# Expert MLP hidden transpose moved from the TensorEngine to the VectorEngine, with the expert weight layout and hand-offs reworked to match

A Trainium2 kernel in raw Bass, reviewed for correctness before it was run.

## The reference

~~~python
import math
import jax
import jax.numpy as jnp
from jax import lax
import numpy as np
D_MODEL = 1024
BATCH = 1
SEQ = 256
DEPTH = 2
ATTN_HEADS = 8
HEAD_DIM = 64
ATTN_WIDTH = ATTN_HEADS * HEAD_DIM
CONV_WIDTH = D_MODEL - ATTN_WIDTH
CONV_K = 3
ROPE_DIM = HEAD_DIM // 4
ROPE_THETA = 500000.0
DILATED_PAIRS = ((128, 1), (512, 4), (2048, 16))
SSM_GROUP = 16
SSM_GROUPS = D_MODEL // SSM_GROUP
SSM_STATE = 64
D_FF = ((8 * D_MODEL // 3 + 255) // 256) * 256
N_EXPERTS = 8
TOP_K = 2
D_FF_EXPERT = 7 * D_MODEL // 2
RMS_EPS = 1e-6
N_EVEN = (DEPTH + 1) // 2
N_ODD = DEPTH // 2
EVEN_SPLITS = (ATTN_WIDTH, 2 * ATTN_WIDTH, 3 * ATTN_WIDTH,
               3 * ATTN_WIDTH + CONV_WIDTH, 3 * ATTN_WIDTH + 2 * CONV_WIDTH)
kernel_name = 'hybrid_dilated_conv_s5_moe_trunk'
def _rmsnorm_f32(x, g):
    xf = x.astype(jnp.float32)
    return xf * lax.rsqrt(jnp.mean(xf * xf, axis=-1, keepdims=True) + RMS_EPS) * g.astype(jnp.float32)
def _ada_norm(x, g, shift, scale):
    y = _rmsnorm_f32(x, g) * (1.0 + scale[:, None, :].astype(jnp.float32)) + shift[:, None, :].astype(jnp.float32)
    return y.astype(x.dtype)
def _rope_tables(positions, dtype):
    inv = ROPE_THETA ** (-jnp.arange(0, ROPE_DIM, 2, dtype=jnp.float32) / ROPE_DIM)
    ang = positions.astype(jnp.float32)[..., None] * inv
    return jnp.cos(ang)[:, :, None, :].astype(dtype), jnp.sin(ang)[:, :, None, :].astype(dtype)
def _partial_rope(t, cos, sin):
    half = ROPE_DIM // 2
    t1 = t[..., :half]
    t2 = t[..., half:ROPE_DIM]
    return jnp.concatenate([t1 * cos - t2 * sin, t2 * cos + t1 * sin, t[..., ROPE_DIM:]], axis=-1)
def _dilated_branch(q, k, v, window, dil):
    bsz, seq, nh, hd = q.shape
    blk = window // dil
    span = blk * dil
    s_pad = -(-seq // span) * span
    nb = s_pad // span
    def to_blocks(t):
        t = jnp.pad(t, ((0, 0), (0, s_pad - seq), (0, 0), (0, 0)))
        return t.reshape(bsz, nb, blk, dil, nh, hd)
    def with_prev(t):
        prev = jnp.pad(t[:, :-1], ((0, 0), (1, 0), (0, 0), (0, 0), (0, 0), (0, 0)))
        return jnp.concatenate([prev, t], axis=2)
    qb = to_blocks(q)
    kc = with_prev(to_blocks(k))
    vc = with_prev(to_blocks(v)).astype(jnp.float32)
    s = jnp.einsum('bnqrhe,bnkrhe->bnrhqk', qb, kc).astype(jnp.float32)
    qi = jnp.arange(blk)[:, None]
    kj = jnp.arange(2 * blk)[None, :]
    dist = blk + qi - kj
    band = (dist >= 0) & (dist <= window // dil)
    has_prev = (jnp.arange(nb)[:, None, None] > 0) | (kj[None] >= blk)
    mask = band[None] & has_prev
    s = jnp.where(mask[:, None, None], s, -jnp.inf)
    m = jnp.max(s, axis=-1, keepdims=True)
    p = jnp.exp(s - m)
    l = jnp.sum(p, axis=-1)
    o = jnp.einsum('bnrhqk,bnkrhe->bnqrhe', p, vc)
    l_t = jnp.transpose(l, (0, 1, 4, 2, 3))
    lse = jnp.transpose(m[..., 0], (0, 1, 4, 2, 3)) + jnp.log(l_t)
    o = (o / l_t[..., None]).reshape(bsz, s_pad, nh, hd)[:, :seq]
    lse = lse.reshape(bsz, s_pad, nh)[:, :seq]
    return o, lse
def _even_mixer(h, cos, sin, w_in, conv_w, w_out):
    bsz, seq, _ = h.shape
    proj = h @ w_in
    q, k, v, b_gate, c_gate, xin = jnp.split(proj, EVEN_SPLITS, axis=-1)
    q = _partial_rope(q.reshape(bsz, seq, ATTN_HEADS, HEAD_DIM), cos, sin) * (HEAD_DIM ** -0.5)
    k = _partial_rope(k.reshape(bsz, seq, ATTN_HEADS, HEAD_DIM), cos, sin)
    v = v.reshape(bsz, seq, ATTN_HEADS, HEAD_DIM)
    outs, lses = zip(*[_dilated_branch(q, k, v, w, d) for (w, d) in DILATED_PAIRS])
    wts = jax.nn.softmax(jnp.stack(lses, axis=0), axis=0)
    a_out = jnp.sum(wts[..., None] * jnp.stack(outs, axis=0), axis=0)
    a_out = a_out.astype(h.dtype).reshape(bsz, seq, ATTN_WIDTH)
    u = c_gate * xin
    conv = lax.conv_general_dilated(u, conv_w[:, None, :], window_strides=(1,),
                                    padding=((CONV_K - 1, 0),),
                                    dimension_numbers=('NWC', 'WIO', 'NWC'),
                                    feature_group_count=CONV_WIDTH)
    b_out = b_gate * conv
    return jnp.concatenate([a_out, b_out], axis=-1) @ w_out
def _diag_scan(a_re, a_im, b_re, b_im):
    def combine(left, right):
        ar_l, ai_l, br_l, bi_l = left
        ar_r, ai_r, br_r, bi_r = right
        return (ar_r * ar_l - ai_r * ai_l,
                ar_r * ai_l + ai_r * ar_l,
                ar_r * br_l - ai_r * bi_l + br_r,
                ar_r * bi_l + ai_r * br_l + bi_r)
    _, _, x_re, x_im = lax.associative_scan(combine, (a_re, a_im, b_re, b_im), axis=0)
    return x_re, x_im
def _s5_mixer(h, a_re, a_im, log_step, b_re, b_im, c_re, c_im, d_skip, glu_w, glu_b):
    bsz, seq, d = h.shape
    f32 = jnp.float32
    hf = h.astype(f32)
    u = hf.reshape(bsz, seq, SSM_GROUPS, SSM_GROUP)
    a_re = a_re.astype(f32)
    a_im = a_im.astype(f32)
    dt = jnp.exp(log_step.astype(f32))[:, None]
    mag = jnp.exp(a_re * dt)
    abar_re = mag * jnp.cos(a_im * dt)
    abar_im = mag * jnp.sin(a_im * dt)
    den = a_re * a_re + a_im * a_im
    nr = abar_re - 1.0
    f_re = (nr * a_re + abar_im * a_im) / den
    f_im = (abar_im * a_re - nr * a_im) / den
    b_re = b_re.astype(f32)
    b_im = b_im.astype(f32)
    bb_re = f_re[..., None] * b_re - f_im[..., None] * b_im
    bb_im = f_re[..., None] * b_im + f_im[..., None] * b_re
    bu_re = jnp.einsum('gpc,bsgc->bsgp', bb_re, u)
    bu_im = jnp.einsum('gpc,bsgc->bsgp', bb_im, u)
    a_seq_re = jnp.broadcast_to(abar_re, (seq, SSM_GROUPS, SSM_STATE))
    a_seq_im = jnp.broadcast_to(abar_im, (seq, SSM_GROUPS, SSM_STATE))
    x_re, x_im = jax.vmap(_diag_scan, in_axes=(None, None, 0, 0))(a_seq_re, a_seq_im, bu_re, bu_im)
    y = (jnp.einsum('gcp,bsgp->bsgc', c_re.astype(f32), x_re)
         - jnp.einsum('gcp,bsgp->bsgc', c_im.astype(f32), x_im))
    y = y.reshape(bsz, seq, d) + d_skip.astype(f32) * hf
    g = jax.nn.gelu(y).astype(h.dtype)
    val, gate = jnp.split(g @ glu_w + glu_b, 2, axis=-1)
    return val * jax.nn.sigmoid(gate)
def _swiglu(h, w_gate, w_up, w_down):
    return (jax.nn.silu(h @ w_gate) * (h @ w_up)) @ w_down
def _moe_swiglu(h, router_w, router_b, w_gate, w_up, w_down):
    bsz, seq, d = h.shape
    hf = h.reshape(bsz * seq, d)
    logits = (hf @ router_w + router_b).astype(jnp.float32)
    probs = jax.nn.softmax(logits, axis=-1)
    top_p, top_i = lax.top_k(probs, TOP_K)
    top_p = top_p / jnp.sum(top_p, axis=-1, keepdims=True)
    gates = jnp.sum(jax.nn.one_hot(top_i, N_EXPERTS, dtype=jnp.float32) * top_p[..., None], axis=1)
    gates = gates.astype(h.dtype)
    out = jnp.zeros_like(hf)
    for e in range(N_EXPERTS):
        out = out + gates[:, e:e + 1] * _swiglu(hf, w_gate[e], w_up[e], w_down[e])
    return out.reshape(bsz, seq, d)
def setup_inputs(seed: int = 0) -> dict:
    key = jax.random.key(seed)
    ks = jax.random.split(key, 32)
    f32 = jnp.float32
    D = D_MODEL
    def nrm(k, shape, scale):
        return jax.random.normal(k, shape, f32) * scale
    x = nrm(ks[0], (BATCH, SEQ, D), 1.0)
    c = nrm(ks[1], (BATCH, D), 1.0)
    offs = jax.random.randint(ks[2], (BATCH, 1), 0, 1024, dtype=jnp.int32)
    positions = offs + jnp.arange(SEQ, dtype=jnp.int32)[None, :]
    mod_w = nrm(ks[3], (DEPTH, D, 6 * D), D ** -0.5)
    mod_b = nrm(ks[4], (DEPTH, 6 * D), 0.02)
    norm_mix_g = 1.0 + nrm(ks[5], (DEPTH, D), 0.02)
    norm_ffn_g = 1.0 + nrm(ks[6], (DEPTH, D), 0.02)
    ev_w_in = nrm(ks[7], (N_EVEN, D, 3 * ATTN_WIDTH + 3 * CONV_WIDTH), D ** -0.5)
    ev_conv_w = nrm(ks[8], (N_EVEN, CONV_K, CONV_WIDTH), CONV_K ** -0.5)
    ev_w_out = nrm(ks[9], (N_EVEN, D, D), D ** -0.5)
    ffn_w_gate = nrm(ks[10], (N_EVEN, D, D_FF), D ** -0.5)
    ffn_w_up = nrm(ks[11], (N_EVEN, D, D_FF), D ** -0.5)
    ffn_w_down = nrm(ks[12], (N_EVEN, D_FF, D), D_FF ** -0.5)
    n_idx = jnp.arange(SSM_STATE, dtype=f32)
    ssm_a_re = -0.5 + nrm(ks[13], (N_ODD, SSM_GROUPS, SSM_STATE), 0.01)
    ssm_a_im = math.pi * n_idx + nrm(ks[14], (N_ODD, SSM_GROUPS, SSM_STATE), 0.01)
    ssm_log_step = jax.random.uniform(ks[15], (N_ODD, SSM_GROUPS), f32, math.log(1e-3), math.log(1e-1))
    ssm_b_re = nrm(ks[16], (N_ODD, SSM_GROUPS, SSM_STATE, SSM_GROUP), (2 * SSM_GROUP) ** -0.5)
    ssm_b_im = nrm(ks[17], (N_ODD, SSM_GROUPS, SSM_STATE, SSM_GROUP), (2 * SSM_GROUP) ** -0.5)
    ssm_c_re = nrm(ks[18], (N_ODD, SSM_GROUPS, SSM_GROUP, SSM_STATE), SSM_STATE ** -0.5)
    ssm_c_im = nrm(ks[19], (N_ODD, SSM_GROUPS, SSM_GROUP, SSM_STATE), SSM_STATE ** -0.5)
    ssm_d = nrm(ks[20], (N_ODD, D), 1.0)
    glu_w = nrm(ks[21], (N_ODD, D, 2 * D), D ** -0.5)
    glu_b = nrm(ks[22], (N_ODD, 2 * D), 0.02)
    moe_router_w = nrm(ks[23], (N_ODD, D, N_EXPERTS), D ** -0.5)
    moe_router_b = nrm(ks[24], (N_ODD, N_EXPERTS), 0.01)
    moe_w_gate = nrm(ks[25], (N_ODD, N_EXPERTS, D, D_FF_EXPERT), D ** -0.5)
    moe_w_up = nrm(ks[26], (N_ODD, N_EXPERTS, D, D_FF_EXPERT), D ** -0.5)
    moe_w_down = nrm(ks[27], (N_ODD, N_EXPERTS, D_FF_EXPERT, D), D_FF_EXPERT ** -0.5)
    final_norm_g = 1.0 + nrm(ks[28], (D,), 0.02)
    return {'x': x, 'c': c, 'positions': positions, 'mod_w': mod_w, 'mod_b': mod_b,
            'norm_mix_g': norm_mix_g, 'norm_ffn_g': norm_ffn_g,
            'ev_w_in': ev_w_in, 'ev_conv_w': ev_conv_w, 'ev_w_out': ev_w_out,
            'ffn_w_gate': ffn_w_gate, 'ffn_w_up': ffn_w_up, 'ffn_w_down': ffn_w_down,
            'ssm_a_re': ssm_a_re, 'ssm_a_im': ssm_a_im, 'ssm_log_step': ssm_log_step,
            'ssm_b_re': ssm_b_re, 'ssm_b_im': ssm_b_im, 'ssm_c_re': ssm_c_re, 'ssm_c_im': ssm_c_im,
            'ssm_d': ssm_d, 'glu_w': glu_w, 'glu_b': glu_b,
            'moe_router_w': moe_router_w, 'moe_router_b': moe_router_b,
            'moe_w_gate': moe_w_gate, 'moe_w_up': moe_w_up, 'moe_w_down': moe_w_down,
            'final_norm_g': final_norm_g}
def reference(x, c, positions, mod_w, mod_b, norm_mix_g, norm_ffn_g,
              ev_w_in, ev_conv_w, ev_w_out, ffn_w_gate, ffn_w_up, ffn_w_down,
              ssm_a_re, ssm_a_im, ssm_log_step, ssm_b_re, ssm_b_im, ssm_c_re, ssm_c_im,
              ssm_d, glu_w, glu_b, moe_router_w, moe_router_b,
              moe_w_gate, moe_w_up, moe_w_down, final_norm_g):
    cos, sin = _rope_tables(positions, x.dtype)
    cond = jax.nn.silu(c)
    for layer in range(DEPTH):
        mod = cond @ mod_w[layer] + mod_b[layer]
        sh_m, sc_m, g_m, sh_f, sc_f, g_f = jnp.split(mod, 6, axis=-1)
        i = layer // 2
        h = _ada_norm(x, norm_mix_g[layer], sh_m, sc_m)
        if layer % 2 == 0:
            mix = _even_mixer(h, cos, sin, ev_w_in[i], ev_conv_w[i], ev_w_out[i])
        else:
            mix = _s5_mixer(h, ssm_a_re[i], ssm_a_im[i], ssm_log_step[i], ssm_b_re[i], ssm_b_im[i],
                            ssm_c_re[i], ssm_c_im[i], ssm_d[i], glu_w[i], glu_b[i])
        x = x + g_m[:, None, :] * mix
        h = _ada_norm(x, norm_ffn_g[layer], sh_f, sc_f)
        if layer % 2 == 0:
            ff = _swiglu(h, ffn_w_gate[i], ffn_w_up[i], ffn_w_down[i])
        else:
            ff = _moe_swiglu(h, moe_router_w[i], moe_router_b[i], moe_w_gate[i], moe_w_up[i], moe_w_down[i])
        x = x + g_f[:, None, :] * ff
    return _rmsnorm_f32(x, final_norm_g).astype(x.dtype)
_drawn_inputs = setup_inputs
def setup_inputs(seed=0):
    import zlib
    import numpy as np
    out = dict(_drawn_inputs(seed))
    spreads = {}
    factors = {'ssm_a_re': 8.0,
     'ssm_b_im': 3.741,
     'ssm_c_re': 2.792,
     'ssm_c_im': 2.976,
     'glu_b': 8.0,
     'moe_router_b': 2.781,
     'final_norm_g': 2.742}
    for name, (base, spread) in spreads.items():
        noise = np.random.default_rng([zlib.crc32(name.encode()), seed]).standard_normal(out[name].shape)
        drawn = base * np.exp(spread * noise) if base else spread * noise
        out[name] = jnp.asarray(drawn.astype(out[name].dtype))
    for name, factor in factors.items():
        out[name] = (out[name] * factor).astype(out[name].dtype)
    return out
~~~

## The kernel before

This version passed the check below.

Parts that the change does not touch are left out, as marked.

~~~python
from contextlib import ExitStack
import numpy as np
import concourse.bass as bass
from concourse import mybir
ALU = mybir.AluOpType
ACT = mybir.ActivationFunctionType
AX = mybir.AxisListType
F32 = mybir.dt.float32
I32 = mybir.dt.int32
P = 128
D = 1024
T = 256
NC = D // P
EPS = 1e-6
HEADS, HEAD = 8, 64
D_FF = 2816
D_FFE = 3584
EXPERTS = 8
FB = 256
FF_UNITS = D_FF // FB
ROUND = 512
ROUNDS = D_FFE // ROUND
BLK = 32
LEAST = 2
SLOT = 128
UPTO = [min(8 * (e + 1), 14 + 2 * e) if e else 8 for e in range(EXPERTS)]
MOST = UPTO[-1]
GATHERS = MOST * BLK // SLOT
GATHERED = [-(-n * BLK // SLOT) for n in UPTO]
GATHER_AT = [range(GATHERED[e - 1] if e else 0, GATHERED[e]) for e in range(EXPERTS)]
GU, DN = 4, 2
STEP = GU + DN
assert T <= 8 * BLK and MOST == 2 * T // BLK + LEAST * (EXPERTS - 2)
GROUPS, GCH, STATES = 64, 16, 64
LB = P // GCH
KB = T // LB
TILES = GROUPS * STATES // P
BATCHES = 4
BT = TILES // BATCHES
RING = 14
PIECE = 2048
W_IN, W_OUT, SSM, GLU = 12, 4, 3 * BATCHES, 8
MOD_GROUPS = 24
DENSE = 2 * MOD_GROUPS + W_IN + W_OUT + 3 * FF_UNITS
PRE = DENSE + SSM + GLU
C_ID, C_ROT, C_ONE, C_TRI, C_BIAS, C_IOTA, C_REV, C_INV = 0, 240, 368, 496, 624, 1008, 1136, 1152
C_EPS, C_QUAD = 1153, 1154
C_THR, C_E1, C_E32, C_SID = 1155, 1161, 1169, 1185
C_ALL = 1213
K_C, K_MODB, K_GAIN, K_CONV, K_D, K_GLUB, K_ARE, K_AIM, K_LS, K_RB, K_RW = 0, 8, 104, 144, 156, 164, 180, 212, 244, 276, 292
K_ALL = 356
MAGIC = 12582912.0
PI_LOW = 3.1415925
# ... lines 54 to 75 left out
PLAN = side_plan()
USE = {(kind, i, s): use for steps in PLAN.values() for kind, i, s, use in steps}
ROW_USES = [use for (kind, _, _), use in USE.items() if kind == "rows"]
# ... lines 79 to 91 left out
ORDER = stream_order()
AT = {key: n for n, key in enumerate(ORDER)}
assert len(ORDER) == DENSE
def trunk_kernel(nc, xt_in, pos_in, cols_in, consts_in, ssm_in, dense_in, expert_in, h_scr, y_scr, ssm_scr, out):
    ctx = ExitStack()
    with ctx:
        def sb(name, cols, dt=F32):
            return ctx.enter_context(nc.sbuf_tensor(name, [P, cols], dt))
        def sem(name):
            return ctx.enter_context(nc.semaphore(name))
        PS = ctx.enter_context(nc.psum_tensor("PS", [P, 8, 512], F32))
# ... lines 103 to 120 left out
        A, B, H = chunked(buf_a), chunked(buf_b[:, :]), chunked(buf_h)
# ... lines 122 to 132 left out
        o = 0
        def take(n):
            nonlocal o
            o += n
            assert o <= 10240
            return work[:, o - n:o]
        qT, kT, vT, bg = take(1024), take(1024), take(1024), take(1024)
        ub = take(4 * (T + 2)).rearrange("p (c t) -> p c t", c=4)
        sco, ptb = take(768), take(768)
        cosF, rtmp = take(288), take(512)
        sinF = take(288)
        ang, ang_k, sin_h = take(288), take(288), take(288)
        att_st = take(64)
        cond32 = take(NC * 32)
        mod_row = take(512)
        posi = take(T).bitcast(I32)
        s_cols = [take(TILES) for _ in range(15)]
        o = 0
        bsm, bt_out, ct_out, t_out = take(2048), take(2048), take(2048), take(2048)
        f_act, f_hid = take(512), take(1024)
        cz, kc = take(512), stat[:, :]
        o = 0
        ust, vbuf, zbuf, xz = take(2048), take(2048), take(2048), take(4096)
        y_sb = vbuf
        gT = zbuf.rearrange("p (c t) -> p c t", c=NC)
        sig = ust
        hg = arena[:, 0:MOST * 256]
        gts = arena[:, MOST * 256:2 * MOST * 256]
        h_tm, sel, places, spread = gts[:, 0:2048], gts[:, 2048:3840], gts[:, 3840:4736], gts[:, 4736:5760]
        o = 0
        def take(n):
            nonlocal o
            o += n
            assert o <= 2432
            return extra[:, o - n:o]
        hbuf, e_act_b, e_hid_b, hidT = take(256), take(256), take(256), take(SLOT)
        reps, gtmp = take(1024), take(256)
        r = [take(16) for _ in range(7)]
        r2 = [take(2) for _ in range(8)]
        over, nbs = take(48), [take(8) for _ in range(3)]
        slot_of = [take(2) for _ in range(2)]
        mod_bT = cols[:, K_MODB:K_MODB + 96]
        def gain(k):
            return cols[:, K_GAIN + 8 * k:K_GAIN + 8 * k + 8]
        def part(k, which):
# ... lines 178 to 185 left out
        ph_re, ph_im = [phasor[:, i * 1024:(i + 1) * 1024].rearrange("p (t k) -> p t k", k=KB) for i in range(2)]
        ring_full = [sem(f"ring_full{s}") for s in range(RING)]
        row_evac, mod_cols, cond_moved = sem("row_evac"), sem("mod_cols"), sem("cond_moved")
        piece_done = sem("piece_done")
        (cols_loaded, x_loaded, tables_loaded, ssm_loaded, dve_step,) = [sem(n) for n in "cols_loaded x_loaded tables_loaded ssm_loaded dve_step".split()]
        (act_step, pool_step, cond_exp, cond_ready, dt_ready,) = [sem(n) for n in "act_step pool_step cond_exp cond_ready dt_ready".split()]
        (decay_arg, mag_ready, angle_ready, sines_ready, powers_ready,) = [sem(n) for n in "decay_arg mag_ready angle_ready sines_ready powers_ready".split()]
        (reversed_ready, squares_ready, sumsq_ready, rms_ready, h_ready,) = [sem(n) for n in "reversed_ready squares_ready sumsq_ready rms_ready h_ready".split()]
        (x_updated, mod_taken, proj_act, proj_dve, rope_psum,) = [sem(n) for n in "x_updated mod_taken proj_act proj_dve rope_psum".split()]
        (rope_ready, u_padded, scores_ready, masked_ready, negmax_ready,) = [sem(n) for n in "rope_ready u_padded scores_ready masked_ready negmax_ready".split()]
        (exp_ready, probs_ready, pt_psum, pt_ready, pv_ready,) = [sem(n) for n in "exp_ready probs_ready pt_psum pt_ready pv_ready".split()]
        (attn_out, conv_out, gate_act, hid_ready, bsm_ready,) = [sem(n) for n in "attn_out conv_out gate_act hid_ready bsm_ready".split()]
        (ct_ready, cz_ready, param_psum, param_evac, bt_spilled,) = [sem(n) for n in "ct_ready cz_ready param_psum param_evac bt_spilled".split()]
        (ct_spilled, t_spilled, h_stored, u_loaded, v_ready,) = [sem(n) for n in "ct_spilled t_spilled h_stored u_loaded v_ready".split()]
        (z_im_ready, scan_ready, xs_re, xs_im, y_evac, xz_zeroed, y_sum) = [sem(n) for n in "z_im_ready scan_ready xs_re xs_im y_evac xz_zeroed y_sum".split()]
        (y_stored, y_loaded, yd_ready, gelu_ready, sig_ready,) = [sem(n) for n in "y_stored y_loaded yd_ready gelu_ready sig_ready".split()]
        (logits_ready, htm_psum, htm_ready, picked_ready, gap_ready,) = [sem(n) for n in "logits_ready htm_psum htm_ready picked_ready gap_ready".split()]
        (pick_exp, pos_ready, items_ready, places_ready, sel_ready,) = [sem(n) for n in "pick_exp pos_ready items_ready places_ready sel_ready".split()]
        (e_gather, hg_ready, spread_ready, spread_psum, reps_ready,) = [sem(n) for n in "e_gather hg_ready spread_ready spread_psum reps_ready".split()]
        (hbuf_ready, gu_done, silu_ready, e_hid, e_turned, hidT_ready,) = [sem(n) for n in "hbuf_ready gu_done silu_ready e_hid e_turned hidT_ready".split()]
        (down_done, acc_done, acc_zeroed, gts_zeroed, gate_part, gt_ready,) = [sem(n) for n in "down_done acc_done acc_zeroed gts_zeroed gate_part gt_ready".split()]
        (e_scat, e_x, final_ready, hid_all,) = [sem(n) for n in "e_scat e_x final_ready hid_all".split()]
        (out_stored,) = [sem(n) for n in "out_stored".split()]
        def slot(n):
            return ring[:, (n % RING) * PIECE:(n % RING + 1) * PIECE]
        def expert_at(rnd, e):
            return PRE + (rnd * EXPERTS + e) * STEP
        def blocks_upto(eng):
            return [eng.value_load(items[0:1, e:e + 1], min_val=LEAST * (e + 1), max_val=UPTO[e]) for e in range(EXPERTS)]
        block = ctx.enter_context(nc.Block())
        @block.sync
        def _(sp):
# ... lines 218 to 233 left out
            sp.wait_ge(items_ready, 1)
            upto = blocks_upto(sp)
            for n in range(PRE + RING, PRE + ROUNDS * EXPERTS * STEP):
                step, k = divmod(n - RING - PRE, STEP)
                rnd, e = divmod(step, EXPERTS)
                if k == 0:
                    sp.wait_ge(gu_done, upto[e] + upto[-1] * rnd)
                if k == GU:
                    sp.wait_ge(down_done, upto[e] + upto[-1] * rnd)
                sp.dma_start(slot(n), expert_in[n - PRE]).then_inc(ring_full[n % RING], 16)
        AT_BT, AT_T, AT_CT = DENSE, DENSE + BATCHES, DENSE + 2 * BATCHES
        AT_GLU = DENSE + SSM
        @block.tensor
        def _(pe):
# ... lines 248 to 293 left out
            def rope(s):
# ... lines 295 to 298 left out
                pe.matmul(PS[:, 3 + s % 2, :], rot, src[:, (s % 2) * 512:(s % 2 + 1) * 512], start=True,
                          stop=True).then_inc(rope_psum, 1)
            for w in range(W_IN):
                if w >= 2:
# ... lines 303 to 320 left out
            def score(h):
# ... lines 322 to 327 left out
                pe.matmul(PS[:, bank, 128:384], qT[r0:r0 + 64, ch + 128:ch + 256], kT[r0:r0 + 64, ch:ch + 256],
                          start=True, stop=True).then_inc(scores_ready, 1)
            def turn(h):
                pe.wait_ge(probs_ready, h + 1)
# ... lines 332 to 337 left out
            def attend(h):
# ... lines 339 to 345 left out
                pe.matmul(PS[r0:r0 + 64, bank, 128:256], vT[:, 512 + h * 64:512 + (h + 1) * 64], pt[:, 256:384],
                          start=False, stop=True, skip_group_check=True).then_inc(pv_ready, 1)
            pe.wait_ge(proj_act, 10)
            pe.wait_ge(proj_dve, 2)
# ... lines 350 to 487 left out
            for m in range(4):
                for i in range(4):
                    tt, c = (4 * m + i) // NC, (4 * m + i) % NC
                    mm = pe.transpose(PS[:, (6, 7, 0, 1)[m], i * P:(i + 1) * P], H[:, c, tt * P:(tt + 1) * P], ident)
                mm.then_inc(htm_psum, 1)
            pe.wait_ge(picked_ready, 1)
            M = r[5]
            pe.matmul(PS[:, 2, 0:8], tri, M[:, 0:8], start=True, stop=True)
            pe.matmul(PS[:, 2, 8:16], tri, M[:, 8:16], start=True, stop=False)
            pe.matmul(PS[:, 2, 8:16], ones, M[:, 0:8], start=False, stop=True)
            pe.matmul(PS[:, 2, 16:24], ones, M[:, 0:8], start=True, stop=False)
            pe.matmul(PS[:, 2, 16:24], ones, M[:, 8:16], start=False, stop=True).then_inc(pos_ready, 1)
            def gather(g):
                pe.wait_ge(sel_ready, g + 1)
# ... lines 502 to 504 left out
                for c in range(NC):
                    for tt in range(2):
                        mm = pe.matmul(PS[:, bank + c // 4, (c % 4) * SLOT:(c % 4 + 1) * SLOT],
                                       h_tm[:, tt * D + c * P:tt * D + (c + 1) * P],
                                       sel[:, tt * MOST * BLK + g * SLOT:tt * MOST * BLK + (g + 1) * SLOT], start=(tt == 0), stop=(tt == 1))
                mm.then_inc(e_gather, 1)
            def spread_turn():
                pe.wait_ge(spread_ready, 1)
                pe.wait_ge(hg_ready, 4)
                for k in range(8):
                    mm = pe.transpose(PS[:, 4 + k // 4, (k % 4) * P:(k % 4 + 1) * P], spread[:, k * P:(k + 1) * P], ident)
                mm.then_inc(spread_psum, 1)
            def turn_hid():
                for i in range(2):
                    mm = pe.transpose(PS[:, 2, i * 64:(i + 1) * 64], e_hid_b[64:128, i * P:(i + 1) * P], ident[64:128, 64:128])
                mm.then_inc(e_turned, 1)
            def gate_up(at, before, fresh):
                for c in range(NC):
                    if fresh and c % 2 == 0:
                        n = at + c // 2
                        pe.wait_ge(ring_full[n % RING], 16 * (n // RING + 1))
                    w = slot(at + c // 2)[:, (c % 2) * 1024:(c % 2 + 1) * 1024]
                    for q in range(4):
                        mm = pe.matmul(PS[32 * q:32 * q + 32, 0, 0:256], hbuf[:, c * BLK:(c + 1) * BLK],
                                       w[:, q * 256:(q + 1) * 256], start=(c == 0), stop=(c == NC - 1))
                    if before and c == 3:
                        turn_hid()
                mm.then_inc(gu_done, 1)
            def e_down(at):
                for ch in range(4):
                    w = slot(at + GU + ch // 2)[:, (ch % 2) * D:(ch % 2 + 1) * D]
                    for q in range(4):
                        mm = pe.matmul(PS[32 * q:32 * q + 32, 1, 0:256], hidT[:, ch * BLK:(ch + 1) * BLK],
                                       w[:, q * 256:(q + 1) * 256], start=(ch == 0), stop=(ch == 3))
                mm.then_inc(down_done, 1)
            pe.wait_ge(htm_ready, 4)
            gather(0)
            gather(1)
            pe.wait_ge(items_ready, 1)
            upto = blocks_upto(pe)
            for rnd in range(ROUNDS):
                for e in range(EXPERTS):
                    at = expert_at(rnd, e)
                    if rnd == 0 and e:
                        for g in GATHER_AT[e]:
                            gather(g)
                        if e == 3:
                            spread_turn()
                    if rnd == 0 and e == 0:
                        pe.wait_ge(hbuf_ready, 1)
                        gate_up(at, False, True)
                    else:
                        first = upto[-1] * rnd + upto[e - 1] if e else upto[-1] * rnd
                        pe.wait_ge(hbuf_ready, first + 1)
                        pe.wait_ge(e_hid, first)
                        gate_up(at, True, True)
                        pe.wait_ge(hidT_ready, first)
                        pe.wait_ge(acc_done, first)
                        e_down(at - STEP)
                    for n in (at + GU, at + GU + 1):
                        pe.wait_ge(ring_full[n % RING], 16 * (n // RING + 1))
                    with pe.Fori(upto[e - 1] + 1 if e else 1, upto[e]) as j:
                        pe.wait_ge(hbuf_ready, j + upto[-1] * rnd + 1)
                        pe.wait_ge(e_hid, j + upto[-1] * rnd)
                        gate_up(at, True, False)
                        pe.wait_ge(hidT_ready, j + upto[-1] * rnd)
                        pe.wait_ge(acc_done, j + upto[-1] * rnd)
                        e_down(at)
            pe.wait_ge(hid_all, 1)
            turn_hid()
            pe.wait_ge(hidT_ready, upto[-1] * ROUNDS)
            pe.wait_ge(acc_done, upto[-1] * ROUNDS)
            e_down(expert_at(ROUNDS - 1, EXPERTS - 1))
            pe.wait_ge(gt_ready, upto[-1] * 1)
            pe.wait_ge(gts_zeroed, 1)
            pe.wait_ge(acc_zeroed, 1)
            pe.wait_ge(acc_done, upto[-1] * ROUNDS + 1)
            for j in range(MOST):
                for h in range(2):
                    for q in range(4):
                        rows = slice(BLK * q, BLK * q + BLK)
                        mm = pe.matmul(PS[:, 4 + q, h * T:(h + 1) * T], acc[rows, j * 256 + h * P:j * 256 + (h + 1) * P],
                                       gts[rows, j * 256:(j + 1) * 256], start=(j == 0 and h == 0),
                                       stop=(j == MOST - 1), skip_group_check=True)
                        if j == MOST - 1 and h == 1:
                            mm.then_inc(e_scat, 1)
            sums(4, 0)
        @block.scalar
        def _(act):
            steps = [0]
            def copy(out_ap, in_ap):
                return act.activation(out_ap, in_ap, ACT.Copy)
            act.dma_start(cols[:, :], cols_in).then_inc(cols_loaded, 16)
# ... lines 598 to 604 left out
            def take_rows(n, group):
                for g in range(group, group + n):
                    act.wait_ge(piece_done, AT["mod", 2 * g + 1] + 1)
                    copy(mod_row, PS[:, 6, :]).then_inc(row_evac, 1)
            def squares(k, wait):
                for cp in range(4):
# ... lines 611 to 630 left out
            for w in (0, 1, 2, 3, 4, 5, 6, 7, 10, 11):
                act.wait_ge(piece_done, AT["in", w] + 1)
                src = PS[:, 1 + w % 2, :]
                if w < 4:
                    copy((qT, kT)[w // 2][:, (w % 2) * 512:(w % 2 + 1) * 512], src).then_inc(proj_act, 1)
                elif w < 6:
                    copy(vT.rearrange("p (t n) -> p t n", t=2)[:, :, (w - 4) * 256:(w - 3) * 256],
# ... lines 638 to 641 left out
                else:
                    copy(bg[:, (w - 10) * 512:(w - 9) * 512], src).then_inc(proj_act, 1)
            def exps(h):
                act.wait_ge(negmax_ready, h + 1)
# ... lines 646 to 652 left out
            for h in range(HEADS):
# ... lines 654 to 658 left out
                if h >= 2:
                    act.wait_ge(pv_ready, h - 1)
                copy(ptb[:, (h % 2) * 384:(h % 2 + 1) * 384], PS[:, (5, 0)[h % 2], 0:384]).then_inc(pt_ready, 1)
            squares(1, x_wait(1))
            root(1, 2)
            take_rows(2, 10)
            def param_take(u, out_ap, n, view=None):
                act.wait_ge(param_psum, psum_count(u))
                src = PS[:, 2 + u % 2, 0:n]
                copy(out_ap, src if view is None else view(src)).then_inc(param_evac, 1)
            def param_step(q, s, use):
                if s in (0, 1):
# ... lines 671 to 693 left out
            for f in range(FF_UNITS):
                act.wait_ge(piece_done, AT["gate", f] + 1)
                if f:
                    act.wait_ge(hid_ready, f)
                act.activation(f_act, PS[:, 0, :], ACT.Silu).then_inc(gate_act, 1)
                for n in (3 * f, 3 * f + 1, 3 * f + 2) + ((3 * FF_UNITS,) if f == FF_UNITS - 1 else ()):
                    for kind, i, s, use in PLAN.get(n, []):
                        if kind == "param":
                            param_step(i, s, use)
                        elif kind == "rows":
                            act.wait_ge(piece_done, AT["mod", 2 * i + 1] + 1)
                            copy(row_late, PS[:, 2 + use % 2, :]).then_inc(param_evac, 1)
                        else:
                            param_take(use, modc[:, 4 * i:4 * i + 4], 4)
# ... lines 708 to 723 left out
            for q in range(BATCHES):
                act.wait_ge(piece_done, AT_T + q + 1)
                copy(ust[:, q * 512:(q + 1) * 512], PS[:, 4 + q, :]).then_inc(y_evac, 1)
            act.wait_ge(y_sum, BATCHES)
            for b in range(LB):
# ... lines 729 to 746 left out
            for m in range(4):
                act.wait_ge(htm_psum, m + 1)
                copy(h_tm[:, m * 512:(m + 1) * 512], PS[:, (6, 7, 0, 1)[m], :]).then_inc(htm_ready, 1)
            act.wait_ge(gap_ready, 1)
            act.activation(r2[5], r2[4], ACT.Exp).then_inc(pick_exp, 1)
            def take_gathered(g):
                act.wait_ge(e_gather, g + 1)
                bank = 6 - 2 * (g % 2)
                copy(hg[:, g * 1024:(g + 1) * 1024].rearrange("p (j c r) -> p c j r", j=4, c=NC),
                     PS[:, bank:bank + 2, :].rearrange("p b (c j r) -> p (b c) j r", c=4, j=4)).then_inc(hg_ready, 1)
            def silu():
                return act.activation(e_act_b[64:128, :], PS[0:64, 0, 0:256], ACT.Silu)
            def take_turned():
                return copy(hidT, PS[:, 2, 0:SLOT])
            take_gathered(0)
            take_gathered(1)
            act.wait_ge(items_ready, 1)
            upto = blocks_upto(act)
            for e in range(EXPERTS):
                for g in GATHER_AT[e] if e else ():
                    take_gathered(g)
                if e == 3:
                    act.wait_ge(spread_psum, 1)
                    copy(reps, PS[:, 4:6, :].rearrange("p b n -> p (b n)")).then_inc(reps_ready, 1)
                if e == 0:
                    act.wait_ge(gu_done, 1)
                    silu().then_inc(silu_ready, 1)
                with act.Fori(upto[e - 1] if e else 1, upto[e]) as j:
                    act.wait_ge(e_turned, j)
                    take_turned().then_inc(hidT_ready, 1)
                    act.wait_ge(gu_done, j + 1)
                    silu().then_inc(silu_ready, 1)
            for rnd in range(1, ROUNDS):
                with act.Fori(0, upto[-1]) as j:
                    act.wait_ge(e_turned, j + upto[-1] * rnd)
                    take_turned().then_inc(hidT_ready, 1)
                    act.wait_ge(gu_done, j + upto[-1] * rnd + 1)
                    silu().then_inc(silu_ready, 1)
            act.wait_ge(e_hid, upto[-1] * ROUNDS)
            act.nop().then_inc(hid_all, 1)
            act.wait_ge(e_turned, upto[-1] * ROUNDS)
            take_turned().then_inc(hidT_ready, 1)
            act.wait_ge(e_x, 4)
            squares(4, lambda cp: None)
            root(4, 0)
            act.wait_ge(final_ready, NC)
            act.dma_start(out, buf_h).then_inc(out_stored, 16)
            act.wait_ge(out_stored, 16)
        @block.vector
        def _(dve):
            steps = [0]
# ... lines 798 to 1063 left out
            best(rest, second, r2[2], r2[3])
            tt(M, first, second, ALU.add).then_inc(picked_ready, 1)
            tt(r2[4], r2[2], r2[0], ALU.subtract).then_inc(gap_ready, 1)
            dve.wait_ge(pick_exp, 1)
# ... lines 1068 to 1073 left out
            link(tt(over3, PS[:, 2, 16:24].unsqueeze(2).broadcast_to([P, EXPERTS, 6]),
                    consts[:, C_THR:C_THR + 6].unsqueeze(1).broadcast_to([P, EXPERTS, 6]), ALU.is_gt))
            link(dve.tensor_reduce(few, over3, AX.X, ALU.add))
            link(dve.tensor_tensor_scan(run, ones[:, 0:8], few, 0.0, ALU.mult, ALU.add))
            tt(items[:, 0:EXPERTS], run, consts[:, C_E1:C_E1 + 8], ALU.add).then_inc(items_ready, 1)
            link(tt(ahead, run, few, ALU.subtract))
            dve.wait_ge(picked_ready, 1)
            link(dve.scalar_tensor_tensor(v2(place), ahead.unsqueeze(1).broadcast_to([P, 2, EXPERTS]), float(BLK),
                                          v2(PS[:, 2, 0:16]), ALU.mult, ALU.add))
            link(tt(place, place, consts[:, C_E32:C_E32 + 16], ALU.add))
            link(tt(rest, first, place, ALU.mult))
            link(dve.tensor_reduce(slot_of[0], v2(rest), AX.X, ALU.add))
            link(tt(rest, second, place, ALU.mult))
            link(dve.tensor_reduce(slot_of[1], v2(rest), AX.X, ALU.add))
            dve.wait_ge(places_ready, 1)
            for g in range(GATHERS):
                for t_ in range(2):
                    part_of = sel[:, t_ * MOST * BLK + g * SLOT:t_ * MOST * BLK + (g + 1) * SLOT]
                    at = places[:, g * SLOT:(g + 1) * SLOT]
                    s = dve.tensor_scalar(part_of, at, slot_of[0][:, t_:t_ + 1], None, ALU.is_equal)
                    if t_ == 1:
                        link(s)
                for t_ in range(2):
                    part_of = sel[:, t_ * MOST * BLK + g * SLOT:t_ * MOST * BLK + (g + 1) * SLOT]
                    at = places[:, g * SLOT:(g + 1) * SLOT]
                    s = dve.scalar_tensor_tensor(part_of, at, slot_of[1][:, t_:t_ + 1], part_of, ALU.is_equal, ALU.add)
                s.then_inc(sel_ready, 1)
            for k, src in enumerate((slot_of[0], slot_of[1], r2[6], r2[7])):
                for t_ in range(2):
                    s = dve.tensor_scalar(spread[:, (2 * k + t_) * P:(2 * k + t_ + 1) * P], ones, src[:, t_:t_ + 1], None, ALU.mult)
            s.then_inc(spread_ready, 1)
            def col(a, at):
                return a[:, bass.ds(at, 1)]
            def wide_block(a, j):
                return a[:, bass.ds(j * 256, 256)]
            def gate_hid():
                return tt(e_hid_b[64:128, :], e_act_b[64:128, :], PS[64:128, 0, 0:256], ALU.mult)
            def keep(dst, rnd):
                if rnd == 0:
                    return dve.tensor_copy(dst, PS[:, 1, 0:256])
                return tt(dst, dst, PS[:, 1, 0:256], ALU.add)
            def gate_rows(j):
                sid = col(consts, j + C_SID)
                dve.scalar_tensor_tensor(wide_block(gts, j), reps[:, 0:256], sid, reps[:, 512:768], ALU.is_equal, ALU.mult)
                dve.scalar_tensor_tensor(gtmp, reps[:, 256:512], sid, reps[:, 768:1024], ALU.is_equal, ALU.mult).then_inc(gate_part, 1)
                dve.wait_ge(gate_part, j + 1)
                tt(wide_block(gts, j), wide_block(gts, j), gtmp, ALU.add).then_inc(gt_ready, 1)
            dve.wait_ge(items_ready, 1)
            blocks = dve.value_load(items[0:1, EXPERTS - 1:EXPERTS], min_val=LEAST * EXPERTS, max_val=MOST)
            dve.wait_ge(acc_zeroed, 1)
            for rnd in range(ROUNDS):
                dve.wait_ge(silu_ready, blocks * rnd + 1 if rnd else 1)
                s = gate_hid()
                s.then_inc(e_hid, 1)
                if rnd:
                    dve.wait_ge(down_done, blocks * rnd)
                    keep(wide_block(acc, blocks - 1), rnd - 1).then_inc(acc_done, 1)
                else:
                    dve.nop().then_inc(acc_done, 1)
                if rnd == 1:
                    dve.wait_ge(reps_ready, 1)
                    dve.wait_ge(gts_zeroed, 1)
                    gate_rows(0)
                with dve.Fori(1, blocks) as j:
                    dve.wait_ge(silu_ready, j + blocks * rnd + 1)
                    gate_hid().then_inc(e_hid, 1)
                    dve.wait_ge(down_done, j + blocks * rnd)
                    keep(wide_block(acc, j - 1), rnd).then_inc(acc_done, 1)
                    if rnd == 1:
                        dve.wait_ge(gt_ready, j)
                        gate_rows(j)
            dve.wait_ge(down_done, blocks * ROUNDS)
            keep(wide_block(acc, blocks - 1), ROUNDS - 1).then_inc(acc_done, 1)
            for q in range(4):
                dve.wait_ge(e_scat, q + 1)
                for h in range(2):
                    s = residual(3, 2 * q + h, PS[:, 4 + q, h * T:(h + 1) * T])
                s.then_inc(e_x, 1)
            normalise(4)
            for c in range(NC):
                dve.tensor_scalar(H[:, c, :], A[:, c, :], gain(4)[:, c:c + 1], None, ALU.mult).then_inc(final_ready, 1)
        @block.gpsimd
        def _(pool):
# ... lines 1157 to 1220 left out
            pool.wait_ge(piece_done, AT_GLU)
            pool.memset(acc[:, LEAST * EXPERTS * 256:], 0.0).then_inc(acc_zeroed, 1)
            for g in range(GATHERS):
                s = pool.tensor_scalar(places[:, g * SLOT:(g + 1) * SLOT], iota, float(SLOT * g), None, ALU.add)
# ... lines 1225 to 1229 left out
            pool.wait_ge(hg_ready, GATHERED[0])
            pool.tensor_copy(hbuf, hg[:, 0:256]).then_inc(hbuf_ready, 1)
            for e in range(EXPERTS):
                if e:
                    pool.wait_ge(hg_ready, GATHERED[e])
                with pool.Fori(upto[e - 1] if e else 1, upto[e]) as j:
                    pool.wait_ge(gu_done, j)
                    load_block(j).then_inc(hbuf_ready, 1)
            pool.wait_ge(e_gather, GATHERS)
            pool.wait_ge(spread_psum, 1)
            pool.memset(gts[:, LEAST * EXPERTS * 256:], 0.0).then_inc(gts_zeroed, 1)
            for rnd in range(1, ROUNDS):
                with pool.Fori(0, upto[-1]) as j:
                    pool.wait_ge(gu_done, j + upto[-1] * rnd)
                    load_block(j).then_inc(hbuf_ready, 1)
def shape_constants():
    t = np.zeros((P, C_ALL), np.float32)
# ... lines 1247 to 1264 left out
    t[:, C_REV:C_REV + 16] = np.tile(8 - np.arange(8), 2)
    t[:, C_EPS] = EPS
    t[::32, C_QUAD] = 1.0
    t[:, C_THR:C_THR + 6] = BLK * np.arange(LEAST, 8)
    t[:, C_E1:C_E1 + 8] = LEAST * (1 + np.arange(8))
    t[:, C_E32:C_E32 + 16] = np.tile(LEAST * BLK * np.arange(8), 2)
    t[:, C_SID:C_SID + MOST] = BLK * np.arange(MOST)[None, :] + np.arange(P)[:, None] % BLK
    return t
def kernel(x, c, positions, mod_w, mod_b, norm_mix_g, norm_ffn_g, ev_w_in, ev_conv_w, ev_w_out, ffn_w_gate, ffn_w_up,
# ... lines 1274 to 1277 left out
    def columns(a):
        return np.asarray(a).reshape(-1, P).T
    def rows_in(w):
        w = np.asarray(w)
        return w.reshape(NC, P, w.shape[1] // FB, FB).transpose(2, 1, 0, 3).reshape(-1, P, PIECE)
    def rows_down(w):
        w = np.asarray(w)
        return w.reshape(w.shape[0] // FB, 2, P, D).transpose(0, 2, 1, 3).reshape(-1, P, PIECE)
    def states(a):
        a = np.asarray(a)
        a = a.reshape((TILES, P) + a.shape[2:])
        return np.moveaxis(a, 0, 1).reshape(P, -1)
    by = {
        "mod": np.concatenate([rows_in(np.asarray(mod_w)[l]) for l in range(2)]),
        "in": rows_in(np.asarray(ev_w_in)[0])[[0, 1, 2, 3, 4, 5, 8, 9, 10, 11, 6, 7]],
        "out": rows_in(np.asarray(ev_w_out)[0]), "gate": rows_in(np.asarray(ffn_w_gate)[0]),
        "up": rows_in(np.asarray(ffn_w_up)[0]), "down": rows_down(np.asarray(ffn_w_down)[0]),
    }
    glu = rows_in(np.asarray(glu_w)[0])[[0, 4, 1, 5, 2, 6, 3, 7]]
    dense_stream = np.concatenate([by[k][i:i + 1] for k, i in ORDER] + [glu])
    w_g, w_u, w_d = [np.asarray(a)[0] for a in (moe_w_gate, moe_w_up, moe_w_down)]
    def halves(w):
        return w.reshape(EXPERTS, NC, P, ROUNDS, 2, 256).transpose(3, 0, 2, 1, 4, 5)
    first = np.concatenate([halves(w_g), halves(w_u)], axis=4).reshape(ROUNDS, EXPERTS, P, GU, PIECE).transpose(0, 1, 3, 2, 4)
    last = w_d.reshape(EXPERTS, ROUNDS, 2, 2, P, D).transpose(1, 0, 4, 3, 2, 5)
    last = last.reshape(ROUNDS, EXPERTS, P, DN, PIECE).transpose(0, 1, 3, 2, 4)
    expert_stream = np.concatenate([first, last], axis=2).reshape(-1, P, PIECE)
    mix_g, ffn_g = np.asarray(norm_mix_g), np.asarray(norm_ffn_g)
    small = np.concatenate([
        columns(c), columns(mod_b), columns(mix_g[0]), columns(ffn_g[0]), columns(mix_g[1]), columns(ffn_g[1]),
        columns(final_norm_g), columns(np.asarray(ev_conv_w)[0]), columns(ssm_d), columns(glu_b),
        states(np.asarray(ssm_a_re)[0]), states(np.asarray(ssm_a_im)[0]),
        states(np.repeat(np.asarray(ssm_log_step)[0][:, None], STATES, 1)),
        np.broadcast_to(np.tile(np.asarray(moe_router_b)[0], 2), (P, 16)),
        np.asarray(moe_router_w)[0].reshape(NC, P, EXPERTS).transpose(1, 0, 2).reshape(P, -1)], axis=1)
    ssm_small = np.concatenate([states(np.asarray(ssm_b_re)[0]), states(np.asarray(ssm_b_im)[0]),
                                states(np.asarray(ssm_c_re)[0].transpose(0, 2, 1)),
                                states(np.asarray(ssm_c_im)[0].transpose(0, 2, 1))], axis=1)
    arrays = {
        "xt": np.asarray(x)[0].T.reshape(NC, P, T).transpose(1, 0, 2).reshape(P, -1),
        "positions": np.asarray(positions), "small": small, "consts": shape_constants(), "ssm_small": ssm_small,
        "dense_stream": dense_stream, "expert_stream": expert_stream,
    }
    arrays = {"in_" + n: np.ascontiguousarray(a) for n, a in arrays.items()}
    nc = bacc.Bacc("TRN2", target_bir_lowering=False, num_devices=1, dynamic_dma_scratch_size=1024)
    args = [nc.dram_tensor(n, a.shape, mybir.dt.from_np(a.dtype), kind="ExternalInput").ap() for n, a in arrays.items()]
    h_scr = nc.dram_tensor("h_scratch", (D, T), F32, kind="Internal").ap()
    y_scr = nc.dram_tensor("y_scratch", (D, T), F32, kind="Internal").ap()
    ssm_scr = nc.dram_tensor("ssm_scratch", (SSM, P, PIECE), F32, kind="Internal").ap()
    out = nc.dram_tensor("out_t", (P, NC * T), F32, kind="ExternalOutput").ap()
    trunk_kernel(nc, *args, h_scr, y_scr, ssm_scr, out)
    res = run_bass_kernel_spmd(nc, [arrays], core_ids=[0]).results[0]["out_t"]
    return np.asarray(res).reshape(P, NC, LB, KB).transpose(3, 2, 1, 0).reshape(1, T, D)
~~~

## The change

Each expert block of 32 tokens previously turned its hidden activations with two TensorE transposes into PSUM, followed by a ScalarE copy into `hidT`. The change interleaves gate and up weights by quarters of 128 features, so that all 128 partitions hold gate columns beside up columns. SiLU and the product then run 128 wide over 128 columns, and one VectorE 32x32 block transpose writes `hidT` directly. The down weights are permuted on the host to the feature order that the block transpose leaves, and the semaphores `e_turned` and `hid_all` go away.

~~~diff
--- before.py
+++ after.py
@@ -164,9 +164,9 @@
             nonlocal o
             o += n
             assert o <= 2432
             return extra[:, o - n:o]
-        hbuf, e_act_b, e_hid_b, hidT = take(256), take(256), take(256), take(SLOT)
+        hbuf, e_act_b, e_hid_b, hidT = take(256), take(SLOT), take(SLOT), take(SLOT)
         reps, gtmp = take(1024), take(256)
         r = [take(16) for _ in range(7)]
         r2 = [take(2) for _ in range(8)]
         over, nbs = take(48), [take(8) for _ in range(3)]
@@ -201,11 +201,11 @@
         (y_stored, y_loaded, yd_ready, gelu_ready, sig_ready,) = [sem(n) for n in "y_stored y_loaded yd_ready gelu_ready sig_ready".split()]
         (logits_ready, htm_psum, htm_ready, picked_ready, gap_ready,) = [sem(n) for n in "logits_ready htm_psum htm_ready picked_ready gap_ready".split()]
         (pick_exp, pos_ready, items_ready, places_ready, sel_ready,) = [sem(n) for n in "pick_exp pos_ready items_ready places_ready sel_ready".split()]
         (e_gather, hg_ready, spread_ready, spread_psum, reps_ready,) = [sem(n) for n in "e_gather hg_ready spread_ready spread_psum reps_ready".split()]
-        (hbuf_ready, gu_done, silu_ready, e_hid, e_turned, hidT_ready,) = [sem(n) for n in "hbuf_ready gu_done silu_ready e_hid e_turned hidT_ready".split()]
+        (hbuf_ready, gu_done, silu_ready, e_hid, hidT_ready,) = [sem(n) for n in "hbuf_ready gu_done silu_ready e_hid hidT_ready".split()]
         (down_done, acc_done, acc_zeroed, gts_zeroed, gate_part, gt_ready,) = [sem(n) for n in "down_done acc_done acc_zeroed gts_zeroed gate_part gt_ready".split()]
-        (e_scat, e_x, final_ready, hid_all,) = [sem(n) for n in "e_scat e_x final_ready hid_all".split()]
+        (e_scat, e_x, final_ready,) = [sem(n) for n in "e_scat e_x final_ready".split()]
         (out_stored,) = [sem(n) for n in "out_stored".split()]
         def slot(n):
             return ring[:, (n % RING) * PIECE:(n % RING + 1) * PIECE]
         def expert_at(rnd, e):
@@ -513,23 +513,17 @@
                 pe.wait_ge(hg_ready, 4)
                 for k in range(8):
                     mm = pe.transpose(PS[:, 4 + k // 4, (k % 4) * P:(k % 4 + 1) * P], spread[:, k * P:(k + 1) * P], ident)
                 mm.then_inc(spread_psum, 1)
-            def turn_hid():
-                for i in range(2):
-                    mm = pe.transpose(PS[:, 2, i * 64:(i + 1) * 64], e_hid_b[64:128, i * P:(i + 1) * P], ident[64:128, 64:128])
-                mm.then_inc(e_turned, 1)
-            def gate_up(at, before, fresh):
+            def gate_up(at, fresh):
                 for c in range(NC):
                     if fresh and c % 2 == 0:
                         n = at + c // 2
                         pe.wait_ge(ring_full[n % RING], 16 * (n // RING + 1))
                     w = slot(at + c // 2)[:, (c % 2) * 1024:(c % 2 + 1) * 1024]
                     for q in range(4):
                         mm = pe.matmul(PS[32 * q:32 * q + 32, 0, 0:256], hbuf[:, c * BLK:(c + 1) * BLK],
                                        w[:, q * 256:(q + 1) * 256], start=(c == 0), stop=(c == NC - 1))
-                    if before and c == 3:
-                        turn_hid()
                 mm.then_inc(gu_done, 1)
             def e_down(at):
                 for ch in range(4):
                     w = slot(at + GU + ch // 2)[:, (ch % 2) * D:(ch % 2 + 1) * D]
@@ -551,28 +545,26 @@
                         if e == 3:
                             spread_turn()
                     if rnd == 0 and e == 0:
                         pe.wait_ge(hbuf_ready, 1)
-                        gate_up(at, False, True)
+                        gate_up(at, True)
                     else:
                         first = upto[-1] * rnd + upto[e - 1] if e else upto[-1] * rnd
                         pe.wait_ge(hbuf_ready, first + 1)
                         pe.wait_ge(e_hid, first)
-                        gate_up(at, True, True)
+                        gate_up(at, True)
                         pe.wait_ge(hidT_ready, first)
                         pe.wait_ge(acc_done, first)
                         e_down(at - STEP)
                     for n in (at + GU, at + GU + 1):
                         pe.wait_ge(ring_full[n % RING], 16 * (n // RING + 1))
                     with pe.Fori(upto[e - 1] + 1 if e else 1, upto[e]) as j:
                         pe.wait_ge(hbuf_ready, j + upto[-1] * rnd + 1)
                         pe.wait_ge(e_hid, j + upto[-1] * rnd)
-                        gate_up(at, True, False)
+                        gate_up(at, False)
                         pe.wait_ge(hidT_ready, j + upto[-1] * rnd)
                         pe.wait_ge(acc_done, j + upto[-1] * rnd)
                         e_down(at)
-            pe.wait_ge(hid_all, 1)
-            turn_hid()
             pe.wait_ge(hidT_ready, upto[-1] * ROUNDS)
             pe.wait_ge(acc_done, upto[-1] * ROUNDS)
             e_down(expert_at(ROUNDS - 1, EXPERTS - 1))
             pe.wait_ge(gt_ready, upto[-1] * 1)
@@ -754,11 +746,9 @@
                 bank = 6 - 2 * (g % 2)
                 copy(hg[:, g * 1024:(g + 1) * 1024].rearrange("p (j c r) -> p c j r", j=4, c=NC),
                      PS[:, bank:bank + 2, :].rearrange("p b (c j r) -> p (b c) j r", c=4, j=4)).then_inc(hg_ready, 1)
             def silu():
-                return act.activation(e_act_b[64:128, :], PS[0:64, 0, 0:256], ACT.Silu)
-            def take_turned():
-                return copy(hidT, PS[:, 2, 0:SLOT])
+                return act.activation(e_act_b, PS[:, 0, 0:SLOT], ACT.Silu)
             take_gathered(0)
             take_gathered(1)
             act.wait_ge(items_ready, 1)
             upto = blocks_upto(act)
@@ -771,22 +761,14 @@
                 if e == 0:
                     act.wait_ge(gu_done, 1)
                     silu().then_inc(silu_ready, 1)
                 with act.Fori(upto[e - 1] if e else 1, upto[e]) as j:
-                    act.wait_ge(e_turned, j)
-                    take_turned().then_inc(hidT_ready, 1)
                     act.wait_ge(gu_done, j + 1)
                     silu().then_inc(silu_ready, 1)
             for rnd in range(1, ROUNDS):
                 with act.Fori(0, upto[-1]) as j:
-                    act.wait_ge(e_turned, j + upto[-1] * rnd)
-                    take_turned().then_inc(hidT_ready, 1)
                     act.wait_ge(gu_done, j + upto[-1] * rnd + 1)
                     silu().then_inc(silu_ready, 1)
-            act.wait_ge(e_hid, upto[-1] * ROUNDS)
-            act.nop().then_inc(hid_all, 1)
-            act.wait_ge(e_turned, upto[-1] * ROUNDS)
-            take_turned().then_inc(hidT_ready, 1)
             act.wait_ge(e_x, 4)
             squares(4, lambda cp: None)
             root(4, 0)
             act.wait_ge(final_ready, NC)
@@ -1106,9 +1088,11 @@
                 return a[:, bass.ds(at, 1)]
             def wide_block(a, j):
                 return a[:, bass.ds(j * 256, 256)]
             def gate_hid():
-                return tt(e_hid_b[64:128, :], e_act_b[64:128, :], PS[64:128, 0, 0:256], ALU.mult)
+                return tt(e_hid_b, e_act_b, PS[:, 0, SLOT:2 * SLOT], ALU.mult)
+            def turn_hid():
+                return dve.transpose(hidT, e_hid_b)
             def keep(dst, rnd):
                 if rnd == 0:
                     return dve.tensor_copy(dst, PS[:, 1, 0:256])
                 return tt(dst, dst, PS[:, 1, 0:256], ALU.add)
@@ -1122,15 +1106,16 @@
             blocks = dve.value_load(items[0:1, EXPERTS - 1:EXPERTS], min_val=LEAST * EXPERTS, max_val=MOST)
             dve.wait_ge(acc_zeroed, 1)
             for rnd in range(ROUNDS):
                 dve.wait_ge(silu_ready, blocks * rnd + 1 if rnd else 1)
-                s = gate_hid()
-                s.then_inc(e_hid, 1)
+                gate_hid().then_inc(e_hid, 1)
                 if rnd:
                     dve.wait_ge(down_done, blocks * rnd)
                     keep(wide_block(acc, blocks - 1), rnd - 1).then_inc(acc_done, 1)
                 else:
                     dve.nop().then_inc(acc_done, 1)
+                dve.wait_ge(e_hid, blocks * rnd + 1 if rnd else 1)
+                turn_hid().then_inc(hidT_ready, 1)
                 if rnd == 1:
                     dve.wait_ge(reps_ready, 1)
                     dve.wait_ge(gts_zeroed, 1)
                     gate_rows(0)
@@ -1138,8 +1123,10 @@
                     dve.wait_ge(silu_ready, j + blocks * rnd + 1)
                     gate_hid().then_inc(e_hid, 1)
                     dve.wait_ge(down_done, j + blocks * rnd)
                     keep(wide_block(acc, j - 1), rnd).then_inc(acc_done, 1)
+                    dve.wait_ge(e_hid, j + blocks * rnd + 1)
+                    turn_hid().then_inc(hidT_ready, 1)
                     if rnd == 1:
                         dve.wait_ge(gt_ready, j)
                         gate_rows(j)
             dve.wait_ge(down_done, blocks * ROUNDS)
@@ -1295,12 +1282,12 @@
     }
     glu = rows_in(np.asarray(glu_w)[0])[[0, 4, 1, 5, 2, 6, 3, 7]]
     dense_stream = np.concatenate([by[k][i:i + 1] for k, i in ORDER] + [glu])
     w_g, w_u, w_d = [np.asarray(a)[0] for a in (moe_w_gate, moe_w_up, moe_w_down)]
-    def halves(w):
-        return w.reshape(EXPERTS, NC, P, ROUNDS, 2, 256).transpose(3, 0, 2, 1, 4, 5)
-    first = np.concatenate([halves(w_g), halves(w_u)], axis=4).reshape(ROUNDS, EXPERTS, P, GU, PIECE).transpose(0, 1, 3, 2, 4)
-    last = w_d.reshape(EXPERTS, ROUNDS, 2, 2, P, D).transpose(1, 0, 4, 3, 2, 5)
+    def quarters(w):
+        return w.reshape(EXPERTS, NC, P, ROUNDS, 4, P).transpose(3, 0, 2, 1, 4, 5)
+    first = np.stack([quarters(w_g), quarters(w_u)], axis=5).reshape(ROUNDS, EXPERTS, P, GU, PIECE).transpose(0, 1, 3, 2, 4)
+    last = w_d.reshape(EXPERTS, ROUNDS, 4, 4, BLK, D).transpose(1, 0, 2, 4, 3, 5)
     last = last.reshape(ROUNDS, EXPERTS, P, DN, PIECE).transpose(0, 1, 3, 2, 4)
     expert_stream = np.concatenate([first, last], axis=2).reshape(-1, P, PIECE)
     mix_g, ffn_g = np.asarray(norm_mix_g), np.asarray(norm_ffn_g)
     small = np.concatenate([
~~~

## The check

The check is the build for the chip, then a run in the instruction-level simulator with its race detector on. The run must end, and the outputs must be finite and agree with the reference within bounds. The ways it can end:

A. it passes
B. a data race: two accesses to the same memory (SBUF, PSUM or DRAM) that nothing orders, a PSUM bank conflict among them
C. a semaphore race: a wait that different increments can meet, or an increment or clear that is not ordered with a wait and can change what the wait sees
D. deadlock or hang: instructions wait on each other for ever, whether the build finds the cycle, the simulator stops, or the run times out
E. NaN or inf turns up in an output or on the way
F. wrong values: finite, but they differ from the reference by more than the check allows
G. a read of memory that was never written or still holds another tile's data, or an access out of bounds
H. the build refuses the kernel: no space, an operand or instruction that the hardware rules do not allow, or a check of the builder such as low-precision accumulation
I. the chip stops the program with an error

## The review, before the run

G is the global block number, N the block count per round.

**Layout.**
- `quarters` with `np.stack(..., axis=5)` gives (round, expert, p, c, q, gate/up, 128). Each chunk is 1024 columns and each q is 256 columns: 128 gate, then 128 up. `w[:, q * 256:(q + 1) * 256]` therefore puts gate quarter q in `PS[32q.., 0, 0:128]` and up quarter q in columns 128:256. `silu` and `gate_hid` read exactly those.
- The Trainium skill's VectorE page says a 128x128 DVE transpose is a 4x4 grid of independently turned 32x32 blocks. So `hidT[32q+a, 32k+t]` is feature 128q+32k+a of token t.
- `w_d.reshape(EXPERTS, ROUNDS, 4, 4, BLK, D).transpose(1, 0, 2, 4, 3, 5)` puts that feature on partition 32q+a, chunk k. `e_down` takes chunk `ch` from slot `ch // 2`, half `ch % 2`, so the contraction matches.

**Shapes and space.** All three scratch tiles are [128,128], fully written before being read. The `extra` allocation falls from 2380 to 2124 of 2432 columns. `gate_hid` has one PSUM input. Operands stay fp32, and only the summation order changes.

**Counts.**
- `hidT_ready` now comes only from DVE, once per block: one outside the Fori and N-1 inside. PE waits for G before `e_down(G-1)` and for N*ROUNDS at the end. These agree.
- `acc_done` is unchanged: N per round, plus one final.
- `e_hid` reaches G+1 at `gate_hid(G)`, and DVE waits for that exact value before `turn_hid`. The same-engine read-after-write is closed.

**Deadlock.** At step G, DVE needs `down_done >= G` before `turn_hid(G)`. PE's `e_down(G-1)` needs only `hidT_ready >= G` and `acc_done >= G`, both from DVE step G-1. `gate_up(G)` is issued before those waits. There is no cycle, and G=0 starts through the nop on `acc_done`.

**Buffers.**
- PSUM bank 0: `gate_up(G)` waits `e_hid >= G`, so both readers of block G-1 are done.
- `e_act_b`: ACT lost its `e_turned` wait. However, `gu_done >= G+1` follows PE's wait on `e_hid >= G`, so `gate_hid(G-1)` has finished reading.
- `hidT`: `turn_hid(G)` follows `down_done >= G`, so `e_down(G-1)` has finished reading.
- PSUM bank 1: `e_down(G-1)` waits `acc_done >= G`, as before.
- Banks 4 and 5: expert 3 has at least two blocks. PE's later `e_hid` wait therefore implies a SiLU that ACT issued after copying `reps`, and the transitive ordering survives.
- Tail: the last `turn_hid` gates the last `e_down`, and ACT's final phase waits `e_x`.

**Least trusted place.** `e_hid_b` is a single buffer that DVE both reads and writes. `turn_hid(G-1)` reads it and `gate_hid(G)` overwrites it. Between them stands only `silu_ready >= G+1`, which derives from `e_hid >= G`, not from `hidT_ready >= G`.

In round 0 only DVE program order separates the read from the overwrite. In round 1 the `gate_part` wait happens to cover it inside the Fori. Elsewhere the code does guard such a reuse: `dve.wait_ge(gt_ready, j)` protects `gtmp`.

The skill's VectorE page describes a pipe flush before the next operation and measures only read-after-write as stale. A write after an earlier read on one in-order engine should be safe. It fails only if the detector demands a semaphore there as well. `dve.wait_ge(hidT_ready, G)` before `gate_hid` would remove the doubt.

**Smaller doubts.** Parts of the code are not shown, so a leftover use of `e_turned` or an alias of `extra` cannot be excluded. The fp32 form of `dve.transpose` is assumed to be accepted.

Chances: A 61%, B 24%, C 2%, D 2%, E 1%, F 4%, G 1%, H 4%, I 1%.

Forecast: A

## The result

The version failed with a data race.

~~~text
RaceCondition: Single-core race (core 0)
WRITE(arena) without proper synchronization with prior op READ(arena) which is DVE instruction #429, but this WRITE is only synchronized with DVE instructions through #428.
Prior Instruction I-12006 : DVE StreamTranspose wait:S[e_hid]>=1 out=[dt.float32@arena_set+14848:[[23936, 128], [1, 128]]] in=[dt.float32@arena_set+14720:[[23936, 128], [1, 128]]]  update:S[hidT_ready]++1
Current Instruction I-12015 : DVE TensorTensor wait:S[silu_ready]>=R[DVE_tmp_12012] out=[dt.float32@arena_set+14720:[[23936, 128], [1, 128]]] in=[dt.float32@arena_set+14592:[[23936, 128], [1, 128]], dt.float32@PS_set+128:[[4096, 128], [1, 128]]] op=AluOpType.mult  update:S[e_hid]++1
~~~

## The repair

A later version passed the same check. Against the failing version:

~~~diff
--- before.py
+++ after.py
@@ -1101,32 +1101,35 @@
                 dve.scalar_tensor_tensor(wide_block(gts, j), reps[:, 0:256], sid, reps[:, 512:768], ALU.is_equal, ALU.mult)
                 dve.scalar_tensor_tensor(gtmp, reps[:, 256:512], sid, reps[:, 768:1024], ALU.is_equal, ALU.mult).then_inc(gate_part, 1)
                 dve.wait_ge(gate_part, j + 1)
                 tt(wide_block(gts, j), wide_block(gts, j), gtmp, ALU.add).then_inc(gt_ready, 1)
             dve.wait_ge(items_ready, 1)
             blocks = dve.value_load(items[0:1, EXPERTS - 1:EXPERTS], min_val=LEAST * EXPERTS, max_val=MOST)
             dve.wait_ge(acc_zeroed, 1)
             for rnd in range(ROUNDS):
                 dve.wait_ge(silu_ready, blocks * rnd + 1 if rnd else 1)
+                if rnd:
+                    dve.wait_ge(hidT_ready, blocks * rnd)
                 gate_hid().then_inc(e_hid, 1)
                 if rnd:
                     dve.wait_ge(down_done, blocks * rnd)
                     keep(wide_block(acc, blocks - 1), rnd - 1).then_inc(acc_done, 1)
                 else:
                     dve.nop().then_inc(acc_done, 1)
                 dve.wait_ge(e_hid, blocks * rnd + 1 if rnd else 1)
                 turn_hid().then_inc(hidT_ready, 1)
                 if rnd == 1:
                     dve.wait_ge(reps_ready, 1)
                     dve.wait_ge(gts_zeroed, 1)
                     gate_rows(0)
                 with dve.Fori(1, blocks) as j:
                     dve.wait_ge(silu_ready, j + blocks * rnd + 1)
+                    dve.wait_ge(hidT_ready, j + blocks * rnd)
                     gate_hid().then_inc(e_hid, 1)
                     dve.wait_ge(down_done, j + blocks * rnd)
                     keep(wide_block(acc, j - 1), rnd).then_inc(acc_done, 1)
                     dve.wait_ge(e_hid, j + blocks * rnd + 1)
                     turn_hid().then_inc(hidT_ready, 1)
                     if rnd == 1:
                         dve.wait_ge(gt_ready, j)
                         gate_rows(j)
             dve.wait_ge(down_done, blocks * ROUNDS)
~~~

## Which parts matter

Each of these was run through the same check:

- only the part of the repair at lines 1110 to 1110 (from `gate_hid().then_inc(e_hid, 1)`) of the failing version: failed with a data race, as before
- only the part of the repair at lines 1124 to 1124 (from `gate_hid().then_inc(e_hid, 1)`) of the failing version: failed with a data race, as before

## Why

The fault is the reuse of `e_hid_b`, a single [128,128] buffer that the VectorEngine (DVE) now both reads and overwrites. `turn_hid` is `dve.transpose(hidT, e_hid_b)`. The next `gate_hid` is `tt(e_hid_b, e_act_b, ...)`. In the reported pair, no wait between them covers the transpose.

The message identifies the pair by address. The prior instruction is a StreamTranspose with input `arena_set+14720` and output `+14848`. The current one is a multiply with output `+14720` and input `+14592`. These offsets are 128 columns apart, matching `e_act_b`, `e_hid_b` and `hidT` in the `take` order.

The transpose carries `wait:S[e_hid]>=1` as a literal. That is the round 0 call outside the Fori, block 0. The multiply waits on a register, `R[DVE_tmp_12012]`, so it is a `gate_hid` inside a Fori or at the head of a later round. The first write to `e_hid_b` after block 0's transpose is trip `j = 1` of round 0. Every later one stands behind a `down_done` wait that covers this transpose, so this trip is the reported one. It waits `silu_ready >= 2`.

That wait reaches back as follows. The second `silu` waits `gu_done >= 2`. `gate_up` of block 1 waits `e_hid >= 1`, which block 0's `gate_hid` increments. TensorE's `hidT_ready` wait comes after that `gate_up`, in front of `e_down`. The chain therefore proves that block 0's `gate_hid` finished and says nothing of block 0's `turn_hid`. DVE's later `dve.wait_ge(down_done, j + blocks * rnd)` would cover the transpose, but it stands after the overwrite.

The earlier version was ordered by this same chain. The transpose ran on TensorE inside `gate_up`, after `c == 3` and before the matmul that increments `gu_done`. So `silu_ready >= j + 1` implied that the previous block had been turned. Moving the reader to DVE took it off the chain, while `gate_hid` kept its old wait.

The repair adds a wait on `hidT_ready` before each `gate_hid` except the first of round 0. `turn_hid` increments `hidT_ready` once per block:
- `dve.wait_ge(hidT_ready, j + blocks * rnd)` inside the Fori demands every earlier block's transpose.
- `dve.wait_ge(hidT_ready, blocks * rnd)` at the head of a round demands the last transpose of the previous round. Round 0 has none, hence `if rnd:`.

Both thresholds are met by transposes already earlier in DVE's own stream, so no cycle arises. The waits give the pair a real completion order; they do not hide the access. Every changed line of the repair belongs to the fault.

The part runs show that both places are needed, since each alone failed with a data race. With only the head-of-round wait, the reported pair inside the loop is untouched. With only the loop wait, the handover between rounds stays open; by the code, the first such place is round 1's head `gate_hid` against round 0's last transpose. The messages of those two runs are not printed, so that attribution is a reading of the code.

The evidence does not settle which DVE instruction is #428. It also does not settle whether round 1's `gate_part` wait alone would order its reuses; that was not run.

## On a chip

Nothing shown settles that a chip would give wrong data. The skill's VectorE page measures stale results between two instructions only for a read after a write on the same engine without a semaphore; here a later write follows an earlier read in one in-order queue. The same page says the gap between Vector operations is not a data-visibility fence and that an instruction that is not held starts earlier, so the code has no stated guarantee either.

## The review in hindsight

The review named the cause exactly and chose another letter. It identified `e_hid_b` as the buffer, `turn_hid(G-1)` and `gate_hid(G)` as the pair, and `silu_ready` as a chain that stops at `e_hid`. Its suggested `dve.wait_ge(hidT_ready, G)` before `gate_hid` is the repair. It still gave A 61% and B 24%.

The step that went wrong is "A write after an earlier read on one in-order engine should be safe", taken as the likely verdict. The sentence after it, "It fails only if the detector demands a semaphore there as well", named the condition that held. The forecast assumed that program order on DVE would count as ordering for the detector. The page it leaned on calls the flush a start-to-start gap and not a fence.

The code already argued the other way. `dve.wait_ge(gt_ready, j)` stands before `gate_rows(j)`, where DVE overwrites `gtmp` after its own earlier read. The review quoted that line as a contrast and did not weigh it. `dve.wait_ge(e_hid, ...)` before `turn_hid` likewise orders DVE against itself.

Comparing with the earlier version would also have helped: there `gu_done` followed the TensorE transpose, so `silu_ready` did cover the reader.

## What to carry to other kernels

When a buffer's reader moves to another engine, follow the writer's existing wait back again and ask whether it still passes through the new reader. Two instructions on one VectorEngine queue are not ordered for this race detector by program order: an overwrite after an earlier read needs a wait that proves the read finished, such as one on the reader's own increment, or an explicit drain between them. Guard every place where the reuse occurs, the loop body and the handover between rounds alike; here either guard alone still failed.
